# A change to a kernel

A Trainium2 kernel in Tile for eight cores. Each change is traced through the code before it is run; then its result is given, and at the end why.

## The inputs

From the reference program:

~~~python
D_MODEL = 1024
BATCH = 1
SEQ = 1024
DEPTH = 2
GRID_W = 64
CTX_LEN = 256
N_MIXERS = 2
MIXER_MLA = 0
MIXER_CONV = 1
N_HEADS = 8
QK_NOPE = 128
QK_ROPE = 64
V_HEAD = 128
Q_LORA = 256
KV_LORA = 128
CONV_W = 3
D_FF = ((8 * D_MODEL + 3 * 256 - 1) // (3 * 256)) * 256
ROPE_THETA = 10000.0
NORM_EPS = 1e-6
Q_BLOCK = 128
ATTN_SCALE = 1.0 / math.sqrt(QK_NOPE + QK_ROPE)
N_MLA_LAYERS = (DEPTH + N_MIXERS - 1) // N_MIXERS
N_CONV_LAYERS = DEPTH // N_MIXERS
kernel_name = "hybrid_mla_shortconv_dit_block"
_drawn_inputs = setup_float32
def setup_float32(seed: int = 0) -> dict:
    key = jax.random.key(0)
    ks = jax.random.split(key, 24)
    f32 = jnp.float32
    def nrm(k, shape, scale):
        return jax.random.normal(k, shape, f32) * scale
    def gain(k, shape):
        return 1.0 + 0.02 * jax.random.normal(k, shape, f32)
    d = D_MODEL
    return {
        "x": nrm(ks[0], (BATCH, SEQ, d), 1.0),
        "c": nrm(ks[1], (BATCH, d), 1.0),
        "ctx": nrm(ks[2], (BATCH, CTX_LEN, d), 1.0),
        "c_ctx": nrm(ks[3], (d,), 1.0),
        "ada_w": nrm(ks[4], (DEPTH, d, 6 * d), 0.5 * d ** -0.5),
        "ada_b": nrm(ks[5], (DEPTH, 6 * d), 0.02),
        "norm_mix": gain(ks[6], (DEPTH, d)),
        "norm_ffn": gain(ks[7], (DEPTH, d)),
        "mla_w_dq": nrm(ks[8], (N_MLA_LAYERS, d, Q_LORA), d ** -0.5),
        "mla_q_norm": gain(ks[9], (N_MLA_LAYERS, Q_LORA)),
        "mla_w_uq": nrm(ks[10], (N_MLA_LAYERS, Q_LORA, N_HEADS * (QK_NOPE + QK_ROPE)), Q_LORA ** -0.5),
        "mla_w_dkv": nrm(ks[11], (N_MLA_LAYERS, d, KV_LORA + QK_ROPE), d ** -0.5),
        "mla_kv_norm": gain(ks[12], (N_MLA_LAYERS, KV_LORA)),
        "mla_w_ukv": nrm(ks[13], (N_MLA_LAYERS, KV_LORA, N_HEADS * (QK_NOPE + V_HEAD)), KV_LORA ** -0.5),
        "mla_w_o": nrm(ks[14], (N_MLA_LAYERS, N_HEADS * V_HEAD, d), (N_HEADS * V_HEAD) ** -0.5),
        "conv_w_in": nrm(ks[15], (N_CONV_LAYERS, d, 3 * d), d ** -0.5),
        "conv_w": nrm(ks[16], (N_CONV_LAYERS, CONV_W, d), CONV_W ** -0.5),
        "conv_w_out": nrm(ks[17], (N_CONV_LAYERS, d, d), d ** -0.5),
        "ffn_w_gate": nrm(ks[18], (DEPTH, d, D_FF), d ** -0.5),
        "ffn_w_up": nrm(ks[19], (DEPTH, d, D_FF), d ** -0.5),
        "ffn_w_down": nrm(ks[20], (DEPTH, D_FF, d), D_FF ** -0.5),
        "final_norm": gain(ks[21], (d,)),
    }
def setup_float32(seed=0):
    import zlib
    import numpy as np
    out = dict(_drawn_inputs(seed))
    spreads = {}
    factors = {'ctx': 6.91,
     'norm_mix': 4.946,
     'norm_ffn': 6.331,
     'mla_q_norm': 8.0,
     'mla_kv_norm': 8.0,
     'final_norm': 2.752}
    for name, (base, spread) in spreads.items():
        noise = np.random.default_rng([zlib.crc32(name.encode()), seed]).standard_normal(out[name].shape)
        drawn = base * np.exp(spread * noise) if base else spread * noise
        out[name] = __import__('jax').numpy.asarray(drawn.astype(out[name].dtype))
    for name, factor in factors.items():
        out[name] = (out[name] * factor).astype(out[name].dtype)
    return out
def setup_inputs():
    return {k: jnp.asarray(v).astype(jnp.bfloat16) for k, v in setup_float32(0).items()}
~~~

## The kernel

This version passes the check below. Parts that the changes do not touch are left out, as marked.

~~~python
import math
import numpy as np
from concourse import bass, mybir
from concourse.masks import make_identity
from concourse.replica_groups import (
    PhysicalAddress,
    get_dma_mask_from_physical,
    logical_to_physical_core_id,
)
A8 = ("core_a", "core_b", "hbm")
DT = mybir.dt
F32, BF, HF = DT.float32, DT.bfloat16, DT.float16
ALU = mybir.AluOpType
AF = mybir.ActivationFunctionType
AX = mybir.AxisListType
PSUM = bass.MemoryType.PSUM
D, T, C, H, FF = 1024, 128, 32, 8, 2816
TC = T + C
NKEY = 8 * TC
SCALE = 1.0 / math.sqrt(192.0)
EPS = 1e-6
GROUPS = [list(range(8))]
def input_shard_spec():
    return {
        "x": (None, A8, None),
        "ctx": (None, A8, None),
        "c": (None, A8),
        "c_ctx": (A8,),
        "ada_w": (None, A8, None),
        "ffn_w_gate": (None, None, "hbm"),
        "ffn_w_up": (None, None, "hbm"),
        "ffn_w_down": (None, "hbm", None),
    }
# ... lines 34 to 44 left out
        ks = np.concatenate([sr, np.zeros((64, 32))], 1)
# ... lines 46 to 49 left out
def kernel(tc, ins, outs):
# ... lines 51 to 54 left out
    SYNC = mybir.DependencyInfo(mybir.DependencyClass.Sync, mybir.DependencyReason.DATA)
    def after(dma, other):
        tc.add_manual_dep(dma.ins, other.ins.name, SYNC, reason="order of DMA queue")
    with ExitStack() as es:
# ... lines 59 to 61 left out
        wk = es.enter_context(tc.sbuf_pool(name="wk", bufs=2))
        wk1 = es.enter_context(tc.sbuf_pool(name="wk1", bufs=1))
# ... lines 64 to 66 left out
        cc2 = const.tile([128, 2], BF, name="cc2")
        aw0 = early.tile([128, 2048], BF, name="aw0")
        xrow = early.tile([128, 1024], BF, name="xrow")
        crow = early.tile([32, 1024], BF, name="crow")
        prmA = early.tile([96, 128], BF, name="prmA")
        prmB = early.tile([67, 128], BF, name="prmB")
        wdkv = early.tile([128, 8, 192], BF, name="wdkv")
        tab = early.tile([128, 448], HF, name="tab")
        wdq = early.tile([128, 8, 256], BF, name="wdq")
        wuq = early.tile([128, 2, 1536], BF, name="wuq")
        wukv = early.tile([128, 2048], BF, name="wukv")
# ... lines 78 to 88 left out
        ev0 = early.tile([128, 9, 32], F32, name="ev0")
        ev1 = acts.tile([128, 8, 32], F32, name="ev1")
        kvall = acts.tile([128, 2, 8, TC], HF, name="kvall")
# ... lines 92 to 95 left out
        idn = const.tile([128, 128], BF, name="idn")
        make_identity(nc, idn[:])
        ones = const.tile([128, 128], BF, name="ones")
        nc.vector.memset(ones[:], 1.0)
        zeros = const.tile([128, 512], BF, name="zeros")
        nc.vector.memset(zeros[:], 0.0)
        eps = const.tile([128, 1], F32, name="eps")
        nc.vector.memset(eps[:], EPS)
        idh = const.tile([128, 128], HF, name="idh")
        nc.vector.tensor_copy(out=idh[:], in_=idn[:])
        ssx = early.tile([128, 4], F32, name="ssx")
        nc.vector.memset(ssx[:], 1.0)
        for o_, n_, src in (
            (42, 1, ins["mla_kv_norm"][:, :]),
            (40, 2, ins["mla_q_norm"].rearrange("l (n p) -> (l n) p", p=128)),
            (16, 16, ins["norm_ffn"].rearrange("l (n p) -> (l n) p", p=128)),
            (43, 24, ins["conv_w"][0].rearrange("w (n p) -> (w n) p", p=128)),
            (32, 8, ins["final_norm"].rearrange("(n p) -> n p", p=128)),
        ):
            nc.gpsimd.dma_start(out=prmB[o_ : o_ + n_, :], in_=src)
        colA = const.tile([128, 96], F32, name="colA")
        colB = const.tile([128, 67], F32, name="colB")
        mod0 = const.tile([128, 16, 2], F32, name="mod0")
        mod1 = const.tile([128, 80], F32, name="mod1")
# ... lines 120 to 122 left out
        cvd = const.tile([128, 24, 128], BF, name="cvd")
        loads = []
        def chunk(src, nk, ncol):
            t = ws.tile([128, 4096], BF, name="wst", tag="wst")
            v = t[:, 0 : nk * ncol].rearrange("p (k n) -> p k n", k=nk)
            d = nc.sync.dma_start(out=v, in_=src)
            if len(loads) >= 3:
                after(d, loads[-3])
            loads.append(d)
            return v
        def rstd_of(ss_ps, n, width):
            lnv = wk.tile([128, 160], F32, name="lnv", tag="lnv")
            nc.scalar.activation(lnv[:, 0:width], ss_ps, AF.Ln, bias=eps[:], scale=1.0 / n)
            r = wk.tile([128, 160], F32, name="rstd", tag="rstd")
            nc.scalar.activation(r[:, 0:width], lnv[:, 0:width], AF.Exp, scale=-0.5)
            return r[:, 0:width]
        GRP = ((0, 4), (4, 6), (6, 8))
        sq = wk1.tile([128, 8, T], BF, name="sq")
        xa = wk1.tile([128, 8, T], F32, name="xa")
        def update(x_out, x_in, y, a, b, gate, A):
            for n in range(a, b):
                nc.vector.scalar_tensor_tensor(
                    out=x_out[:, n, :], in0=y(n), scalar=gate[:, n : n + 1], in1=x_in[:, n, :], op0=ALU.mult, op1=ALU.add
                )
            for n in range(a, b, 2):
                nc.scalar.activation(sq[:, n : n + 2, :], x_out[:, n : n + 2, :], AF.Square)
            if A is not None:
                for n in range(a, b):
                    eng = nc.gpsimd if n < 4 else nc.vector
                    eng.tensor_scalar(
                        out=xa[:, n, :], in0=x_out[:, n, :], scalar1=A[:, n : n + 1], scalar2=None, op0=ALU.mult
                    )
        NORM_ORDER = (0, 1, 4, 5, 6, 2, 3, 7)
        def normed(dst, Bcol, gap=None):
            ss = bank(5)
            for k in range(8):
                if k == 6 and gap is not None:
                    gap(0)
                nc.tensor.matmul(ss[:, 0:T], lhsT=ones[:], rhs=sq[:, k, :], start=k == 0, stop=k == 7)
            if gap is not None:
                gap(1)
            busy(4, 3)
            r = rstd_of(ss[:, 0:T], D, T)
            xr = wk1.tile([128, 8, T], F32, name="xr", tag="xr")
            def mul(k):
                nc.vector.tensor_tensor(
                    out=xr[:, k : k + 2, :], in0=xa[:, k : k + 2, :], in1=r.unsqueeze(1).to_broadcast([128, 2, T]), op=ALU.mult
                )
            def add(k):
                nc.vector.tensor_tensor(
                    out=dst[:, k : k + 2, :], in0=xr[:, k : k + 2, :],
                    in1=Bcol[:, k : k + 2].unsqueeze(2).to_broadcast([128, 2, T]), op=ALU.add,
                )
            mul(0)
            add(0)
            mul(4)
            mul(6)
            mul(2)
            add(2)
            for k in range(4, 8):
                nc.scalar.activation(dst[:, k, :], xr[:, k, :], AF.Identity, bias=Bcol[:, k : k + 1])
        def opened(i):
            p_ = bank(i)
            nc.tensor.matmul(p_[:], lhsT=idn[:], rhs=zeros[:], start=True, stop=False, skip_group_check=True)
            return p_
        def first_tiles(ws_, ps_, src):
            for k in NORM_ORDER:
                for w_, p_ in zip(ws_, ps_):
                    for j in range(4):
                        nc.tensor.matmul(
                            p_[:, j * 128 : j * 128 + 128], lhsT=w_[:, k, j * 128 : j * 128 + 128], rhs=src[:, k, :],
                            start=False, stop=k == NORM_ORDER[7], skip_group_check=True,
                        )
        xc = acts.tile([128, 8, T], BF, name="xc")
        xA = acts.tile([128, 8, T], F32, name="xA")
        qabs = acts.tile([128, 8, T], HF, name="qabs")
        qr2 = acts.tile([128, 8, T], HF, name="qr2")
        ckvk = acts.tile([128, 10, 128], HF, name="ckvk")
        oT = acts.tile([128, 8, 128], HF, name="oT")
        qsc = const.tile([128, 2], F32, name="qsc")
        ps = es.enter_context(tc.tile_pool(name="ps", bufs=1, space=PSUM))
        def bank(i, dt=F32):
            return ps.tile(
                [128, 2048 // mybir.dt.size(dt)], dt, name=f"b{i}", tag=f"b{i}_{mybir.dt.size(dt)}", offset=i * 2048
            )
        def busy(n, i, w=512):
            p_ = bank(i)
            for _ in range(n):
                nc.tensor.matmul(p_[:, 0:w], lhsT=ones[:], rhs=zeros[:, 0:w], start=True, stop=True)
        if True:
            ce = early.tile([128, 2], F32, name="ce")
            nc.scalar.activation(ce[:], cc2[:], AF.Exp, scale=-1.0)
            nc.vector.tensor_scalar(out=ce[:], in0=ce[:], scalar1=1.0, scalar2=None, op0=ALU.add)
            cr = early.tile([128, 2], F32, name="cr")
            nc.vector.reciprocal(out=cr[:], in_=ce[:])
            cs = early.tile([128, 2], F32, name="cs")
            nc.vector.tensor_tensor(out=cs[:], in0=cc2[:], in1=cr[:], op=ALU.mult)
            c4 = const.tile([128, 2, 2], BF, name="c4")
# ... lines 221 to 230 left out
            snd0 = early.tile([128, 32], F32, name="snd0")
# ... lines 232 to 250 left out
            sqj = early.tile([128, 512], BF, name="sqj")
            sqv = early.tile([128, 512], BF, name="sqv")
            lnx = early.tile([128, 2], F32, name="lnx")
            rx = early.tile([128, 2], F32, name="rx")
            xs = early.tile([128, 1024], HF, name="xs")
            cs_ = early.tile([32, 1024], HF, name="cs_")
            def squares_a(row, n_, c_):
                nc.scalar.activation(sqj[0:n_, :], row[:, 0:512], AF.Square, accum_out=ssx[0:n_, c_ : c_ + 1])
            def squares_v(row, n_, c_):
                nc.vector.scalar_tensor_tensor(
                    out=sqv[0:n_, :], in0=row[:, 512:1024], scalar=1.0, in1=row[:, 512:1024], op0=ALU.mult, op1=ALU.mult,
                    accum_out=ssx[0:n_, c_ + 2 : c_ + 3],
                )
            def total(n_, c_):
                nc.vector.tensor_tensor(
                    out=ssx[0:n_, c_ : c_ + 1], in0=ssx[0:n_, c_ : c_ + 1], in1=ssx[0:n_, c_ + 2 : c_ + 3], op=ALU.add
                )
            def rows_rstd(n_, c_):
                o_ = lnx[0:n_, c_ : c_ + 1]
                nc.scalar.activation(o_, ssx[0:n_, c_ : c_ + 1], AF.Ln, bias=eps[0:n_, :], scale=1.0 / D)
                nc.scalar.activation(rx[0:n_, c_ : c_ + 1], o_, AF.Exp, scale=-0.5)
# ... lines 272 to 296 left out
            XR = [bank(0, HF), bank(1, HF)]
# ... lines 298 to 311 left out
            A0 = early.tile([128, 8, 2], F32, name="A0")
# ... lines 313 to 315 left out
            h0 = early.tile([128, 8, TC], HF, name="h0")
            xcr = early.tile([128, 8, 32], F32, name="xcr")
            def h0_tile(k):
                src = XR[k > 2][:, k * 128 : k * 128 + 128]
                if k < 3:
                    nc.vector.tensor_scalar(
                        out=h0[:, k, 0:T], in0=src, scalar1=A0[:, k, 0:1], scalar2=mod0[:, k, 0:1],
                        op0=ALU.mult, op1=ALU.add,
                    )
                else:
                    nc.scalar.activation(h0[:, k, 0:T], src, AF.Identity, bias=mod0[:, k, 0:1], scale=A0[:, k, 0:1])
# ... lines 327 to 334 left out
            wkr = early.tile([128, 8, 2, 128], BF, name="wkr")
# ... lines 336 to 347 left out
            KO = (3, 4, 0, 5, 1, 6, 2, 7)
            pq = opened(7)[:, 0:256].rearrange("p (j t) -> p j t", j=2)
            def q_latent(ks):
                for k in ks:
                    for j in range(2):
                        nc.tensor.matmul(
                            pq[:, j, :], lhsT=wdq[:, k, j * 128 : j * 128 + 128], rhs=h0[:, k, 0:T],
                            start=False, stop=k == KO[7], skip_group_check=True,
                        )
# ... lines 357 to 360 left out
            sqk = wk.tile([128, 160], BF, name="sqk", tag="sqk")
# ... lines 362 to 371 left out
            kvs = early.tile([128, 2, TC], HF, name="kvs")
            t1 = wk.tile([128, 160], F32, name="t1", tag="t1")
            nc.vector.tensor_tensor(out=t1[:], in0=pk[1], in1=tab[:, 0:160], op=ALU.mult)
            t2 = wk.tile([128, 160], F32, name="t2", tag="t2")
# ... lines 376 to 380 left out
            qa = early.tile([128, 2, 128], HF, name="qa")
# ... lines 382 to 395 left out
            wukT = early.tile([128, 8, 128], BF, name="wukT")
# ... lines 397 to 400 left out
            wqr = early.tile([128, 2, 8, 128], BF, name="wqr")
# ... lines 402 to 415 left out
            fdg = const.tile([128, 8, 128], F32, name="fdg")
# ... lines 417 to 420 left out
            qn = [wk.tile([128, 512], HF, name="qn", tag="qn") for _ in range(2)]
            def q_nope(g, p_):
                for i in range(4):
                    h = g * 4 + i
                    for j in range(2):
                        nc.tensor.matmul(
                            p_[:, i * 128 : i * 128 + 128], lhsT=wuq[:, j, h * 192 : h * 192 + 128], rhs=qa[:, j, :],
                            start=j == 0, stop=j == 1,
                        )
                nc.scalar.copy(out=qn[g][:], in_=p_[:])
            def q_rope(g, p_):
                for i in range(4):
                    for j in range(2):
# ... lines 434 to 442 left out
                )
            def q_absorb(g, p_):
                for i in range(4):
                    nc.tensor.matmul(
                        p_[:, i * 128 : i * 128 + 128], lhsT=wukT[:, g * 4 + i, :], rhs=qn[g][:, i * 128 : i * 128 + 128],
                        start=True, stop=True,
                    )
                nc.scalar.copy(out=qabs[:, g * 4 : g * 4 + 4, :].rearrange("p i t -> p (i t)"), in_=p_[:])
            sqq = wk.tile([128, 2, 128], BF, name="sqq", tag="sqq")
# ... lines 452 to 464 left out
        if True:
            kvT = kvall[:, 0].rearrange("p r t -> p (r t)")
            krT = kvall[:, 1].rearrange("p r t -> p (r t)")
            olq = acts.tile([128, 8, 128], HF, name="olq")
            olT = acts.tile([128, 8, 128], HF, name="olT")
            S, nm, prob, rl, pT, l_, Yb = {}, {}, {}, {}, {}, {}, {}
            def score(h):
                S[h] = ps.tile([128, 1536], F32, name="S", tag=f"S{h % 2}", offset=(h % 2) * 6144)
                for a, n in ((0, 512), (512, 512), (1024, 256)):
                    nc.tensor.matmul(S[h][:, a : a + n], lhsT=qabs[:, h, :], rhs=kvT[:, a : a + n], start=True, stop=False)
                    nc.tensor.matmul(S[h][:, a : a + n], lhsT=qr2[:, h, :], rhs=krT[:, a : a + n], start=False, stop=True)
            def maxi(h):
                mx = wk.tile([128, 1], F32, name="mx", tag="mx")
                nc.vector.tensor_reduce(out=mx[:], in_=S[h][:, 0:NKEY], axis=AX.X, op=ALU.max)
                nm[h] = wk.tile([128, 1], F32, name="nm", tag="nm")
                nc.vector.tensor_scalar(out=nm[h][:], in0=mx[:], scalar1=qsc[:, 1:2], scalar2=None, op0=ALU.mult)
            def expo(h):
                prob[h] = wk.tile([128, NKEY], HF, name="prob", tag="prob")
                l_[h] = wk.tile([128, 1], F32, name="l", tag="l", bufs=4)
                nc.scalar.activation(
                    prob[h][:], S[h][:, 0:NKEY], AF.Exp, bias=nm[h][:], scale=qsc[:, 0:1], accum_out=l_[h][:]
                )
            def trans(h):
                X = bank(6, HF)
                for i in range(8):
                    nc.tensor.transpose(X[:, i * 128 : i * 128 + 128], prob[h][:, i * 128 : i * 128 + 128], idh[:])
                Yb[h] = bank(7, HF)
                for i in range(2):
                    c0 = 1024 + i * 128
                    nc.tensor.transpose(Yb[h][:, i * 128 : i * 128 + 128], prob[h][:, c0 : c0 + 128], idh[:])
                pT[h] = wk.tile([128, 10, 128], HF, name="pT", tag="pT")
                pf = pT[h][:].rearrange("p a b -> p (a b)")
                nc.vector.tensor_copy(out=pf[:, 0:1024], in_=X[:])
                nc.scalar.copy(out=pf[:, 1024:1280], in_=Yb[h][:, 0:256])
                rl[h] = wk.tile([128, 1], F32, name="rl", tag="rl", bufs=3)
                nc.vector.reciprocal(out=rl[h][:], in_=l_[h][:])
            def pv(h):
                o_ = Yb[h][:, 512:768].bitcast(F32)
                for i in range(10):
                    nc.tensor.matmul(o_, lhsT=pT[h][:, i, :], rhs=ckvk[:, i, :], start=i == 0, stop=i == 9)
                nc.scalar.activation(olq[:, h, :], o_, AF.Identity, scale=rl[h][:])
            def values_a(a, b, pz):
                for h in range(a, b):
                    nc.tensor.transpose(pz[:, (h - a) * 128 : (h - a) * 128 + 128], olq[:, h, :], idh[:])
                nc.vector.tensor_copy(
                    out=olT[:, a:b, :].rearrange("p i t -> p (i t)"), in_=pz[:, 0 : (b - a) * 128]
                )
            def values_b(a, b, po):
                for h in range(a, b):
                    nc.tensor.matmul(
                        po[:, (h - a) * 128 : (h - a) * 128 + 128], lhsT=wukv[:, h * 256 + 128 : h * 256 + 256],
                        rhs=olT[:, h, :], start=True, stop=True,
                    )
                nc.scalar.copy(out=oT[:, a:b, :].rearrange("p i t -> p (i t)"), in_=po[:, 0 : (b - a) * 128])
            score(0)
            maxi(0)
            for tag, a, n in ((6, 0, 8), (7, 8, 2)):
                pz = bank(tag, HF)
                for i in range(n):
                    nc.tensor.transpose(pz[:, i * 128 : i * 128 + 128], kvT[:, (a + i) * 128 : (a + i) * 128 + 128], idh[:])
                nc.scalar.copy(out=ckvk[:, a : a + n, :].rearrange("p a b -> p (a b)"), in_=pz[:, 0 : n * 128])
            score(1)
            expo(0)
            snd1 = acts.tile([128, 80], F32, name="snd1")
            def ada2(dst, a, b, o_=0):
                for n in range(a, b):
                    nc.tensor.matmul(
                        dst[:, (n - o_) * 2 : (n - o_) * 2 + 2],
                        lhsT=aw1[n // 32][:, 0, (n % 32) * 128 : (n % 32) * 128 + 128],
                        rhs=c4f[:, 0:2], start=True, stop=True,
                    )
            GI = (0, 0, 0, 0, 1, 1, 2, 2)
            def wo_y(n):
                c0 = (n - GRP[GI[n]][0]) * 128
                return B_[GI[n]][:, c0 : c0 + 128]
            def wo_part(k0, k1, ns):
                for n in ns:
                    for k in range(k0, k1):
                        nc.tensor.matmul(
                            wo_y(n), lhsT=wo[k // 4][:, k % 4, n * 128 : n * 128 + 128],
                            rhs=oT[:, k, :], start=False, stop=k == 7, skip_group_check=True,
                        )
            A_ = bank(7)
            ada2(A_, 0, 32)
            maxi(1)
            nc.vector.tensor_reduce(
                out=snd1[:, 0:32], in_=A_[:, 0:64].rearrange("p (n b) -> p n b", b=2), axis=AX.X, op=ALU.add
            )
            inc = cc.remote_dma_broadcast_einops(
                ev1[:], snd1[:, 0:32], remote_sem=cc.sems[2], repeat="R p f -> S p R f"
            )
            cc.wait_inc(cc.sems[2], inc, acquire=[ev1[:]])
            for j in range(8):
# ... lines 558 to 561 left out
                    expo(j + 1)
                if j == 6:
                    B_ = [opened(2)]
                if j == 7:
                    wo_part(0, 4, range(0, 3))
                if j > 0:
                    pv(j - 1)
                if j == 6:
                    values_a(0, 4, bank(0, HF))
                trans(j)
                if j == 6:
                    values_b(0, 4, bank(1))
            wo_part(0, 4, range(3, 4))
            B_ += [opened(3), opened(4)]
            values_a(4, 7, bank(0, HF))
            wo_part(0, 4, range(4, 5))
            pv(7)
            values_b(4, 7, bank(1))
            wo_part(0, 4, range(5, 7))
            values_a(7, 8, bank(0, HF))
            wo_part(0, 4, range(7, 8))
            wo_part(4, 7, range(0, 1))
            values_b(7, 8, bank(1))
            wo_part(4, 7, range(1, 5))
            nc.vector.tensor_reduce(out=mod1[:, 0:32], in_=ev1[:].rearrange("p r f -> p f r"), axis=AX.X, op=ALU.add)
            nc.vector.tensor_tensor(out=mod1[:, 0:32], in0=mod1[:, 0:32], in1=colA[:, 16:48], op=ALU.add)
            g1 = [mod1[:, 0:8], mod1[:, 48:56]]
            sh2 = [mod1[:, 8:16], mod1[:, 56:64]]
            g2 = [mod1[:, 24:32], mod1[:, 72:80]]
            sh1_1 = mod1[:, 32:40]
            Affn = const.tile([128, 2, 8], F32, name="Affn")
            Amix = const.tile([128, 8], F32, name="Amix")
            def acol(dst, s, w_):
                nc.vector.scalar_tensor_tensor(out=dst, in0=s, scalar=1.0, in1=w_, op0=ALU.add, op1=ALU.mult)
            acol(Affn[:, 0, :], mod1[:, 16:24], nffn[0])
            for a, b in GRP:
                wo_part(4, 7, range(max(a, 5), b))
                wo_part(7, 8, range(a, b))
                update(xA, xc, wo_y, a, b, g1[0], Affn[:, 0, :])
        es3.close()
        es2.close()
        late = es.enter_context(tc.sbuf_pool(name="late", bufs=1, reuse_waits="tile"))
        def proj(wch, src, a, b, tag):
            y = bank(tag)
            for n in range(a, b):
                for k in range(8):
                    nc.tensor.matmul(
                        y[:, (n - a) * 128 : (n - a) * 128 + 128],
                        lhsT=wch[k // 4][:, k % 4, n * 128 : n * 128 + 128],
                        rhs=src[:, k, :],
                        start=k == 0,
                        stop=k == 7,
                    )
            return y
        es4 = es.enter_context(ExitStack())
        hP = [late.tile([128, 8, T], BF, name=f"hP{i}") for i in range(2)]
        prt = [late.tile([128, 8, T], BF, name=f"prt{i}") for i in range(2)]
        ebuf = late.tile([128, 10, 16], BF, name="ebuf")
        ev2 = late.tile([128, 8, 48], F32, name="ev2")
# ... lines 621 to 627 left out
        sem_h, sem_p, sem_e = cc.sems[0:2], cc.sems[2:6], cc.sems[6]
        def to_partner(dst, src, sem):
            for arm in tc.SwitchCoreId([mybir.EngineType.Pool], n=128):
                phys = logical_to_physical_core_id(arm.logical ^ 1, arm.node_id_4, trn_type="TRN2")
                pa = PhysicalAddress.from_phys(phys)
                cc.remote_dma(
                    dst,
                    src,
                    remote_sem=sem,
                    pid=pa.pnc,
                    routing_id=pa.rid,
                    dma_engine_mask=get_dma_mask_from_physical(arm.pa.phys, phys),
                )
            cc.wait_inc(sem, 16, acquire=[dst])
        GN = (4, 4, 3)
        fin = late.tile([128, 8, 1024], BF, name="fin")
        def ffn(i, xT, A_next, gap=None):
            wgr = ins["ffn_w_gate"][i].rearrange("(k p) n -> p k n", p=128)
            wur = ins["ffn_w_up"][i].rearrange("(k p) n -> p k n", p=128)
            wdr = ins["ffn_w_down"][i].rearrange("(k p) n -> p k n", p=128)
            hT = wk1.tile([128, 8, T], BF, name="hT", tag="hT")
            w = []
            for g in range(3):
                cols = slice(g * 512, g * 512 + GN[g] * 128)
                w.append((chunk(wgr[:, :, cols], 8, GN[g] * 128), chunk(wur[:, :, cols], 8, GN[g] * 128)))
            cd = [chunk(wdr[:, g * 4 : g * 4 + GN[g], :], GN[g], 1024) for g in range(3)]
            p0 = [opened(6), opened(7)]
            normed(hT, sh2[i], gap)
            nc.scalar.preload_act_table_set("silu_and_others")
            to_partner(hP[i][:], hT[:], sem_h[i])
            if i == 0:
                inc = cc.remote_dma_broadcast_einops(
                    ev2[:], snd1[:, 32:80], remote_sem=cc.sems[7], repeat="R p f -> S p R f"
                )
                cc.wait_inc(cc.sems[7], inc, acquire=[ev2[:]])
                nc.gpsimd.memset(fin[:], 0.0)
            first_tiles(w[0], p0, hT)
            aT = late.tile([128, 2, 11, T], BF, name="aT", tag="aT")
            flip = False
            for g, half in ((0, 0), (1, 0), (0, 1), (1, 1), (2, 1), (2, 0)):
                n = GN[g]
                src = hP[i] if half else hT
                if g == 0 and half == 0:
                    pg, pu = p0
                else:
                    flip = not flip
                    pg, pu = (bank(0), bank(1)) if flip else (bank(6), bank(7))
                    for w_, p_ in zip(w[g], (pg, pu)):
                        for j in range(n):
                            for k in range(8):
                                nc.tensor.matmul(
                                    p_[:, j * 128 : j * 128 + 128],
                                    lhsT=w_[:, k, j * 128 : j * 128 + 128],
                                    rhs=src[:, k, :],
                                    start=k == 0,
                                    stop=k == 7,
                                )
                sg = wk.tile([128, 512], BF, name="sg", tag="sg")
                nc.scalar.activation(sg[:, 0 : n * 128], pg[:, 0 : n * 128], AF.Silu)
                nc.vector.tensor_tensor(
                    out=aT[:, half, g * 4 : g * 4 + n, :].rearrange("p a b -> p (a b)"),
                    in0=pu[:, 0 : n * 128],
                    in1=sg[:, 0 : n * 128],
                    op=ALU.mult,
                )
            nc.scalar.preload_act_table_set("natural_log_exp_and_others")
            if i == 0:
                nc.vector.tensor_reduce(
                    out=mod1[:, 32:80], in_=ev2[:].rearrange("p r f -> p f r"), axis=AX.X, op=ALU.add
                )
                nc.vector.tensor_tensor(out=mod1[:, 32:80], in0=mod1[:, 32:80], in1=colA[:, 48:96], op=ALU.add)
                acol(Affn[:, 1, :], mod1[:, 64:72], nffn[1])
                acol(Amix[:], mod1[:, 40:48], nmix[1])
            def down(half, n0, n1, tag):
                y = bank(tag)
                for d in range(n0, n1):
                    for k in range(11):
                        nc.tensor.matmul(
                            y[:, (d - n0) * 128 : (d - n0) * 128 + 128],
                            lhsT=cd[k // 4][:, k % 4, d * 128 : d * 128 + 128],
                            rhs=aT[:, half, k, :],
                            start=k == 0,
                            stop=k == 10,
                        )
                return y
            yb = late.tile([128, 8, T], BF, name="yb", tag="yb")
            for p in range(2):
                y = down(1, p * 4, p * 4 + 4, 3 + p)
                yp = yb[:, p * 4 : p * 4 + 4, :].rearrange("p a b -> p (a b)")
                if p:
                    nc.vector.tensor_copy(out=yp, in_=y[:])
                else:
                    nc.scalar.copy(out=yp, in_=y[:])
                to_partner(prt[i][:, p * 4 : p * 4 + 4, :], yb[:, p * 4 : p * 4 + 4, :], sem_p[i * 2 + p])
            for d in range(8):
                nc.vector.scalar_tensor_tensor(
                    out=xT[:, d, :], in0=prt[i][:, d, :], scalar=g2[i][:, d : d + 1], in1=xT[:, d, :],
                    op0=ALU.mult, op1=ALU.add,
                )
            for (a, b), t in zip(GRP, (2, 3, 4)):
                y = down(0, a, b, t)
                update(xT, xT, lambda n: y[:, (n - a) * 128 : (n - a) * 128 + 128], a, b, g2[i], A_next)
        p2 = []
        def mods1(part):
            if part == 0:
                p2.append(bank(1))
                ada2(p2[0], 32, 50, 32)
            else:
                ada2(p2[0], 50, 80, 32)
                nc.vector.tensor_reduce(
                    out=snd1[:, 32:80], in_=p2[0][:, 0:96].rearrange("p (n b) -> p n b", b=2), axis=AX.X, op=ALU.add
                )
        ffn(0, xA, Amix, mods1)
        hT = wk1.tile([128, 8, T], BF, name="hT", tag="hT")
        wir = ins["conv_w_in"][0].rearrange("(k p) n -> p k n", p=128)
        pid_v = nc.vector.partition_id()
        z = late.tile([128, 8, 130], BF, name="z")
        nc.vector.memset(ebuf[:, 0, :], 0.0)
        nc.vector.memset(ebuf[:, 9, :], 0.0)
        bt = late.tile([128, 8, 128], BF, name="bt")
        def mm_in(c_, tag):
            p_ = bank(tag)[:].rearrange("p (j t) -> p j t", j=4)
            for j in range(4):
                for k in range(8):
                    nc.tensor.matmul(
                        p_[:, j, :], lhsT=c_[:, k, j * 128 : j * 128 + 128], rhs=hT[:, k, :], start=k == 0, stop=k == 7
                    )
            return p_
        cw = [
            (chunk(wir[:, :, 1024 + g * 512 : 1536 + g * 512], 8, 512), chunk(wir[:, :, 2048 + g * 512 : 2560 + g * 512], 8, 512))
            for g in range(2)
        ]
        cb = [chunk(wir[:, :, g * 512 : g * 512 + 512], 8, 512) for g in range(2)]
        wcr = ins["conv_w_out"][0].rearrange("(k p) n -> p k n", p=128)
        wc = [chunk(wcr[:, j * 4 : j * 4 + 4, :], 4, 1024) for j in range(2)]
        p0 = [opened(0), opened(1)]
        normed(hT, sh1_1)
        first_tiles(cw[0], p0, hT)
        for g in range(2):
            if g:
                p_c, p_x = mm_in(cw[1][0], 6), mm_in(cw[1][1], 7)
            else:
                p_c, p_x = (p_[:].rearrange("p (j t) -> p j t", j=4) for p_ in p0)
            ct = wk1.tile([128, 4, 128], F32, name="ct", tag="ct")
            nc.scalar.copy(out=ct[:], in_=p_c)
            nc.vector.tensor_tensor(out=z[:, g * 4 : g * 4 + 4, 1:129], in0=p_x, in1=ct[:], op=ALU.mult)
        esnd = late.tile([128, 2, 8], BF, name="esnd")
        nc.vector.tensor_copy(out=esnd[:, 0, :], in_=z[:, :, 1])
        nc.vector.tensor_copy(out=esnd[:, 1, :], in_=z[:, :, 128])
# ... lines 777 to 780 left out
        for g in range(2):
            p_b = mm_in(cb[g], g)
            nc.scalar.copy(out=bt[:, g * 4 : g * 4 + 4, :], in_=p_b)
        gate2 = nc.vector.tensor_copy(
            out=z[:, :, 0:1], in_=ebuf[:, bass.ds(pid_v, 1), 8:16].rearrange("p o k -> p k o")
# ... lines 786 to 789 left out
        uT = late.tile([128, 8, 128], BF, name="uT")
        for g in range(2):
# ... lines 792 to 801 left out
            nc.vector.tensor_tensor(
                out=uT[:, g * 4 : g * 4 + 4, :], in0=p_u, in1=bt[:, g * 4 : g * 4 + 4, :], op=ALU.mult
            )
        for (a, b), t in zip(GRP, (2, 3, 4)):
            y = proj(wc, uT, a, b, t)
            update(xA, xA, lambda n: y[:, (n - a) * 128 : (n - a) * 128 + 128], a, b, g1[1], Affn[:, 1, :])
        n_loads = len(loads)
        ffn(1, xA, None)
        after(loads[n_loads], gate2)
        es4.close()
        ysb = late.tile([128, 1024], BF, name="ysb")
        pieces = ((0, 2), (2, 4), (4, 6), (6, 8))
        cc = es.enter_context(tc.collective(replica_groups=GROUPS, shared_outs=[fin[:]], sems=len(pieces)))
        OB = (bank(0), bank(1), bank(6))
        ss = bank(5)
        for b_, (a, b) in enumerate(GRP):
            for k in range(a, b):
                if k == 6:
                    for i in range(6):
                        nc.tensor.matmul(ss[:, 0:1], lhsT=sq[:, i, :], rhs=ones[:, 0:1], start=i == 0, stop=False)
                nc.tensor.matmul(
                    OB[b_][:, (k - a) * 128 : (k - a) * 128 + 128], lhsT=xA[:, k, :], rhs=fdg[:, k, :], start=True, stop=True
                )
                if k == 6:
                    for i in range(6, 8):
                        nc.tensor.matmul(ss[:, 0:1], lhsT=sq[:, i, :], rhs=ones[:, 0:1], start=False, stop=i == 7)
        r = rstd_of(ss[:, 0:1], D, 1)
        for p_, (a, b) in enumerate(pieces):
            src = OB[(0, 0, 1, 2)[p_]][:, (256 if p_ == 1 else 0) :][:, 0:256]
# ... lines 831 to 839 left out
                def phys_of(r_):
                    return logical_to_physical_core_id(arm.logical - rank + r_, arm.node_id_4, trn_type="TRN2")
                def mask(r_):
                    return get_dma_mask_from_physical(phys_of(r_), phys_of(0))
# ... lines 844 to 857 left out
~~~

## The check

Each version is built for the chip and then run in the instruction-level simulator with its race detector on. The run must end, and the outputs must be finite and agree with the reference within bounds. A version can fail by a data race, a semaphore race, a deadlock, NaN or inf, wrong values, a read of memory that it has not written, or a refusal by the build. The simulator fills memory that was never written with NaN and refuses most reads of bytes that still belong to an earlier tile. Tile gives a tile its slot at its first write; tiles of one tag take their slots in the order in which the code first writes them, while other ready work may be reordered; a deadlock over slots is found when the kernel is built.

## Change 1, to the kernel above

~~~diff
--- before.py
+++ after.py
@@ -138,61 +138,74 @@
             return r[:, 0:width]
         GRP = ((0, 4), (4, 6), (6, 8))
         sq = wk1.tile([128, 8, T], BF, name="sq")
-        xa = wk1.tile([128, 8, T], F32, name="xa")
-        def update(x_out, x_in, y, a, b, gate, A):
+        xab = wk1.tile([128, 8, 130], BF, name="xab")
+        def update(x_out, x_in, y, a, b, gate, A, B):
+            if a == 0 and A is not None:
+                nc.vector.tensor_copy(out=xab[:, :, 128], in_=B)
             for n in range(a, b):
                 nc.vector.scalar_tensor_tensor(
                     out=x_out[:, n, :], in0=y(n), scalar=gate[:, n : n + 1], in1=x_in[:, n, :], op0=ALU.mult, op1=ALU.add
                 )
             for n in range(a, b, 2):
+                if a == 0 and A is not None:
+                    nc.gpsimd.tensor_scalar(
+                        out=xab[:, n, 0:128], in0=x_out[:, n, :], scalar1=A[:, n : n + 1], scalar2=None, op0=ALU.mult
+                    )
+                    nc.scalar.activation(
+                        xab[:, n + 1, 0:128], x_out[:, n + 1, :], AF.Identity, scale=A[:, n + 1 : n + 2]
+                    )
                 nc.scalar.activation(sq[:, n : n + 2, :], x_out[:, n : n + 2, :], AF.Square)
-            if A is not None:
+            if a > 0 and A is not None:
                 for n in range(a, b):
-                    eng = nc.gpsimd if n < 4 else nc.vector
-                    eng.tensor_scalar(
-                        out=xa[:, n, :], in0=x_out[:, n, :], scalar1=A[:, n : n + 1], scalar2=None, op0=ALU.mult
-                    )
-        NORM_ORDER = (0, 1, 4, 5, 6, 2, 3, 7)
-        def normed(dst, Bcol, gap=None):
+                    nc.vector.tensor_scalar(
+                        out=xab[:, n, 0:128], in0=x_out[:, n, :], scalar1=A[:, n : n + 1], scalar2=None, op0=ALU.mult
+                    )
+        FAST = (1, 0, 3, 2, 4, 5, 6, 7)
+        def normed(dst, x, A, B, ws_, ps_):
             ss = bank(5)
-            for k in range(8):
-                if k == 6 and gap is not None:
-                    gap(0)
-                nc.tensor.matmul(ss[:, 0:T], lhsT=ones[:], rhs=sq[:, k, :], start=k == 0, stop=k == 7)
-            if gap is not None:
-                gap(1)
-            busy(4, 3)
+            def sums(ks):
+                for k in ks:
+                    nc.tensor.matmul(ss[:, 0:T], lhsT=ones[:], rhs=sq[:, k, :], start=k == 0, stop=k == 7)
+            sums(range(4))
+            for i, k in enumerate(FAST):
+                for w_, p_ in zip(ws_, ps_):
+                    for j in range(3):
+                        nc.tensor.matmul(
+                            p_[:, j * 129 : j * 129 + 129], lhsT=w_[:, k, j * 128 : j * 128 + 128], rhs=xab[:, k, 0:129],
+                            start=False, stop=i == 7, skip_group_check=True,
+                        )
+                if i == 3:
+                    sums(range(4, 8))
             r = rstd_of(ss[:, 0:T], D, T)
             xr = wk1.tile([128, 8, T], F32, name="xr", tag="xr")
-            def mul(k):
-                nc.vector.tensor_tensor(
-                    out=xr[:, k : k + 2, :], in0=xa[:, k : k + 2, :], in1=r.unsqueeze(1).to_broadcast([128, 2, T]), op=ALU.mult
-                )
-            def add(k):
-                nc.vector.tensor_tensor(
-                    out=dst[:, k : k + 2, :], in0=xr[:, k : k + 2, :],
-                    in1=Bcol[:, k : k + 2].unsqueeze(2).to_broadcast([128, 2, T]), op=ALU.add,
-                )
-            mul(0)
-            add(0)
-            mul(4)
-            mul(6)
-            mul(2)
-            add(2)
-            for k in range(4, 8):
-                nc.scalar.activation(dst[:, k, :], xr[:, k, :], AF.Identity, bias=Bcol[:, k : k + 1])
+            for k in range(8):
+                nc.vector.scalar_tensor_tensor(
+                    out=xr[:, k, :], in0=x[:, k, :], scalar=A[:, k : k + 1], in1=r, op0=ALU.mult, op1=ALU.mult
+                )
+                nc.scalar.activation(dst[:, k, :], xr[:, k, :], AF.Identity, bias=B[:, k : k + 1])
+            return r
+        def unscaled(p_, r, tag):
+            v = p_[:, 0:387].rearrange("p (j t) -> p j t", t=129)
+            t = wk1.tile([128, 3, T], F32, name=tag, tag=tag)
+            b_ = wk1.tile([128, 3], F32, name=tag + "b", tag=tag + "b")
+            nc.vector.tensor_tensor(
+                out=t[:], in0=v[:, :, 0:128], in1=r.unsqueeze(1).to_broadcast([128, 3, T]), op=ALU.mult
+            )
+            nc.vector.tensor_copy(out=b_[:], in_=v[:, :, 128])
+            return t, b_
         def opened(i):
             p_ = bank(i)
             nc.tensor.matmul(p_[:], lhsT=idn[:], rhs=zeros[:], start=True, stop=False, skip_group_check=True)
             return p_
-        def first_tiles(ws_, ps_, src):
-            for k in NORM_ORDER:
-                for w_, p_ in zip(ws_, ps_):
-                    for j in range(4):
-                        nc.tensor.matmul(
-                            p_[:, j * 128 : j * 128 + 128], lhsT=w_[:, k, j * 128 : j * 128 + 128], rhs=src[:, k, :],
-                            start=False, stop=k == NORM_ORDER[7], skip_group_check=True,
-                        )
+        def first_tiles(outs_, src):
+            for k in range(8):
+                for o_, w_, j in outs_:
+                    nc.tensor.matmul(
+                        o_, lhsT=w_[:, k, j * 128 : j * 128 + 128], rhs=src[:, k, :],
+                        start=False, stop=k == 7, skip_group_check=True,
+                    )
+        def cols(p_, j):
+            return p_[:, j * 128 : j * 128 + 128]
         xc = acts.tile([128, 8, T], BF, name="xc")
         xA = acts.tile([128, 8, T], F32, name="xA")
         qabs = acts.tile([128, 8, T], HF, name="qabs")
@@ -503,6 +516,8 @@
                 for i in range(10):
                     nc.tensor.matmul(o_, lhsT=pT[h][:, i, :], rhs=ckvk[:, i, :], start=i == 0, stop=i == 9)
                 nc.scalar.activation(olq[:, h, :], o_, AF.Identity, scale=rl[h][:])
+            def half0():
+                return ps.tile([128, 512], HF, name="half0", tag="half0", offset=0)
             def values_a(a, b, pz):
                 for h in range(a, b):
                     nc.tensor.transpose(pz[:, (h - a) * 128 : (h - a) * 128 + 128], olq[:, h, :], idh[:])
@@ -562,23 +577,26 @@
                     expo(j + 1)
                 if j == 6:
                     B_ = [opened(2)]
+                    p2 = ps.tile([128, 128], F32, name="p2", tag="p2", offset=1024)
+                    ada2(p2, 32, 48, 32)
                 if j == 7:
+                    ada2(p2, 48, 64, 32)
                     wo_part(0, 4, range(0, 3))
                 if j > 0:
                     pv(j - 1)
                 if j == 6:
-                    values_a(0, 4, bank(0, HF))
+                    values_a(0, 4, half0())
                 trans(j)
                 if j == 6:
                     values_b(0, 4, bank(1))
             wo_part(0, 4, range(3, 4))
             B_ += [opened(3), opened(4)]
-            values_a(4, 7, bank(0, HF))
+            values_a(4, 7, half0())
             wo_part(0, 4, range(4, 5))
             pv(7)
             values_b(4, 7, bank(1))
             wo_part(0, 4, range(5, 7))
-            values_a(7, 8, bank(0, HF))
+            values_a(7, 8, half0())
             wo_part(0, 4, range(7, 8))
             wo_part(4, 7, range(0, 1))
             values_b(7, 8, bank(1))
@@ -597,7 +615,7 @@
             for a, b in GRP:
                 wo_part(4, 7, range(max(a, 5), b))
                 wo_part(7, 8, range(a, b))
-                update(xA, xc, wo_y, a, b, g1[0], Affn[:, 0, :])
+                update(xA, xc, wo_y, a, b, g1[0], Affn[:, 0, :], sh2[0])
         es3.close()
         es2.close()
         late = es.enter_context(tc.sbuf_pool(name="late", bufs=1, reuse_waits="tile"))
@@ -639,20 +657,26 @@
                     dma_engine_mask=get_dma_mask_from_physical(arm.pa.phys, phys),
                 )
             cc.wait_inc(sem, 16, acquire=[dst])
-        GN = (4, 4, 3)
+        GN, GS = (3, 4, 4), (0, 3, 7)
         fin = late.tile([128, 8, 1024], BF, name="fin")
-        def ffn(i, xT, A_next, gap=None):
+        def ffn(i, xT, A_next, B_next):
             wgr = ins["ffn_w_gate"][i].rearrange("(k p) n -> p k n", p=128)
             wur = ins["ffn_w_up"][i].rearrange("(k p) n -> p k n", p=128)
             wdr = ins["ffn_w_down"][i].rearrange("(k p) n -> p k n", p=128)
             hT = wk1.tile([128, 8, T], BF, name="hT", tag="hT")
             w = []
             for g in range(3):
-                cols = slice(g * 512, g * 512 + GN[g] * 128)
-                w.append((chunk(wgr[:, :, cols], 8, GN[g] * 128), chunk(wur[:, :, cols], 8, GN[g] * 128)))
-            cd = [chunk(wdr[:, g * 4 : g * 4 + GN[g], :], GN[g], 1024) for g in range(3)]
+                cs = slice(GS[g] * 128, (GS[g] + GN[g]) * 128)
+                w.append((chunk(wgr[:, :, cs], 8, GN[g] * 128), chunk(wur[:, :, cs], 8, GN[g] * 128)))
+            cd = [chunk(wdr[:, g * 4 : min(g * 4 + 4, 11), :], min(4, 11 - g * 4), 1024) for g in range(3)]
             p0 = [opened(6), opened(7)]
-            normed(hT, sh2[i], gap)
+            r = normed(hT, xT, Affn[:, i, :], sh2[i], w[0], p0)
+            p1 = [opened(0), opened(1)]
+            if i == 0:
+                ada2(p2, 64, 80, 32)
+                nc.vector.tensor_reduce(
+                    out=snd1[:, 32:80], in_=p2[:, 0:96].rearrange("p (n b) -> p n b", b=2), axis=AX.X, op=ALU.add
+                )
             nc.scalar.preload_act_table_set("silu_and_others")
             to_partner(hP[i][:], hT[:], sem_h[i])
             if i == 0:
@@ -661,14 +685,22 @@
                 )
                 cc.wait_inc(cc.sems[7], inc, acquire=[ev2[:]])
                 nc.gpsimd.memset(fin[:], 0.0)
-            first_tiles(w[0], p0, hT)
+            first_tiles([(cols(p1[a], j), w[1][a], j) for a in range(2) for j in range(4)], hT)
             aT = late.tile([128, 2, 11, T], BF, name="aT", tag="aT")
-            flip = False
-            for g, half in ((0, 0), (1, 0), (0, 1), (1, 1), (2, 1), (2, 0)):
+            tg, bg = unscaled(p0[0], r, "tg")
+            tu, bu = unscaled(p0[1], r, "tu")
+            sg = wk.tile([128, 512], BF, name="sg", tag="sg")
+            for j in range(3):
+                nc.scalar.activation(cols(sg, j), tg[:, j, :], AF.Silu, bias=bg[:, j : j + 1])
+                nc.vector.scalar_tensor_tensor(
+                    out=aT[:, 0, j, :], in0=tu[:, j, :], scalar=bu[:, j : j + 1], in1=cols(sg, j), op0=ALU.add, op1=ALU.mult
+                )
+            flip = True
+            for g, half in ((1, 0), (0, 1), (1, 1), (2, 1), (2, 0)):
                 n = GN[g]
                 src = hP[i] if half else hT
-                if g == 0 and half == 0:
-                    pg, pu = p0
+                if g == 1 and half == 0:
+                    pg, pu = p1
                 else:
                     flip = not flip
                     pg, pu = (bank(0), bank(1)) if flip else (bank(6), bank(7))
@@ -685,7 +717,7 @@
                 sg = wk.tile([128, 512], BF, name="sg", tag="sg")
                 nc.scalar.activation(sg[:, 0 : n * 128], pg[:, 0 : n * 128], AF.Silu)
                 nc.vector.tensor_tensor(
-                    out=aT[:, half, g * 4 : g * 4 + n, :].rearrange("p a b -> p (a b)"),
+                    out=aT[:, half, GS[g] : GS[g] + n, :].rearrange("p a b -> p (a b)"),
                     in0=pu[:, 0 : n * 128],
                     in1=sg[:, 0 : n * 128],
                     op=ALU.mult,
@@ -726,18 +758,8 @@
                 )
             for (a, b), t in zip(GRP, (2, 3, 4)):
                 y = down(0, a, b, t)
-                update(xT, xT, lambda n: y[:, (n - a) * 128 : (n - a) * 128 + 128], a, b, g2[i], A_next)
-        p2 = []
-        def mods1(part):
-            if part == 0:
-                p2.append(bank(1))
-                ada2(p2[0], 32, 50, 32)
-            else:
-                ada2(p2[0], 50, 80, 32)
-                nc.vector.tensor_reduce(
-                    out=snd1[:, 32:80], in_=p2[0][:, 0:96].rearrange("p (n b) -> p n b", b=2), axis=AX.X, op=ALU.add
-                )
-        ffn(0, xA, Amix, mods1)
+                update(xT, xT, lambda n: y[:, (n - a) * 128 : (n - a) * 128 + 128], a, b, g2[i], A_next, B_next)
+        ffn(0, xA, Amix, sh1_1)
         hT = wk1.tile([128, 8, T], BF, name="hT", tag="hT")
         wir = ins["conv_w_in"][0].rearrange("(k p) n -> p k n", p=128)
         pid_v = nc.vector.partition_id()
@@ -761,16 +783,27 @@
         wcr = ins["conv_w_out"][0].rearrange("(k p) n -> p k n", p=128)
         wc = [chunk(wcr[:, j * 4 : j * 4 + 4, :], 4, 1024) for j in range(2)]
         p0 = [opened(0), opened(1)]
-        normed(hT, sh1_1)
-        first_tiles(cw[0], p0, hT)
-        for g in range(2):
-            if g:
-                p_c, p_x = mm_in(cw[1][0], 6), mm_in(cw[1][1], 7)
-            else:
-                p_c, p_x = (p_[:].rearrange("p (j t) -> p j t", j=4) for p_ in p0)
-            ct = wk1.tile([128, 4, 128], F32, name="ct", tag="ct")
-            nc.scalar.copy(out=ct[:], in_=p_c)
-            nc.vector.tensor_tensor(out=z[:, g * 4 : g * 4 + 4, 1:129], in0=p_x, in1=ct[:], op=ALU.mult)
+        r = normed(hT, xA, Amix, sh1_1, cw[0], p0)
+        q = [opened(6), opened(7), opened(3)]
+        first_tiles(
+            [(cols(q[0], a), cw[0][a], 3) for a in range(2)]
+            + [(cols(q[1 + a], j), cw[1][a], j) for a in range(2) for j in range(4)],
+            hT,
+        )
+        tg, bg = unscaled(p0[0], r, "tg")
+        tu, bu = unscaled(p0[1], r, "tu")
+        ct = wk1.tile([128, 4, 128], F32, name="ct", tag="ct")
+        for j in range(3):
+            nc.scalar.activation(ct[:, j, :], tg[:, j, :], AF.Identity, bias=bg[:, j : j + 1])
+            nc.vector.scalar_tensor_tensor(
+                out=z[:, j, 1:129], in0=tu[:, j, :], scalar=bu[:, j : j + 1], in1=ct[:, j, :], op0=ALU.add, op1=ALU.mult
+            )
+        nc.scalar.copy(out=ct[:, 3, :], in_=cols(q[0], 0))
+        nc.vector.tensor_tensor(out=z[:, 3, 1:129], in0=cols(q[0], 1), in1=ct[:, 3, :], op=ALU.mult)
+        ct = wk1.tile([128, 4, 128], F32, name="ct", tag="ct")
+        p_c, p_x = (p_[:].rearrange("p (j t) -> p j t", j=4) for p_ in q[1:])
+        nc.scalar.copy(out=ct[:], in_=p_c)
+        nc.vector.tensor_tensor(out=z[:, 4:8, 1:129], in0=p_x, in1=ct[:], op=ALU.mult)
         esnd = late.tile([128, 2, 8], BF, name="esnd")
         nc.vector.tensor_copy(out=esnd[:, 0, :], in_=z[:, :, 1])
         nc.vector.tensor_copy(out=esnd[:, 1, :], in_=z[:, :, 128])
@@ -804,9 +837,9 @@
             )
         for (a, b), t in zip(GRP, (2, 3, 4)):
             y = proj(wc, uT, a, b, t)
-            update(xA, xA, lambda n: y[:, (n - a) * 128 : (n - a) * 128 + 128], a, b, g1[1], Affn[:, 1, :])
+            update(xA, xA, lambda n: y[:, (n - a) * 128 : (n - a) * 128 + 128], a, b, g1[1], Affn[:, 1, :], sh2[1])
         n_loads = len(loads)
-        ffn(1, xA, None)
+        ffn(1, xA, None, None)
         after(loads[n_loads], gate2)
         es4.close()
         ysb = late.tile([128, 1024], BF, name="ysb")
~~~

### Trace

1. The hunks, in order.
 - `xa` (F32) becomes `xab` [128,8,130] BF. `update` gains `B` and writes `xab[:, :, 128]`.
 - `normed` multiplies the unnormalised `xab` by the weights into `ps_`, 3 × 129 columns per bank, and returns `r`. `unscaled`, `cols` and a new `first_tiles` appear, and `busy(4, 3)` goes from `normed`.
 - `half0()` is a PSUM tile at offset 0, 1024 bytes, and replaces `bank(0, HF)` in `values_a`.
 - `p2` is a PSUM tile at offset 1024, 512 bytes. Its `ada2` calls move to j == 6, j == 7 and `ffn(0)`.
 - `ffn`: `GN` = (3,4,4), `GS` = (0,3,7), `p1 = [opened(0), opened(1)]`, `mods1` removed.
 - The convolution uses banks 0, 1 and then 6, 7, 3. Callers pass `B`.

2. Is the algebra of `normed` kept? The old operand was h = x·A·r + B, and `r` depends only on the token, because `ones` sums `sq` over partitions. So Wᵀh = r·Wᵀ(xA) + WᵀB. Column 128 of each 129-column group holds WᵀB. For j = 0, 1, 2 the groups are 0..128, 129..257 and 258..386, and `p_[:, 0:387]` covers them. The bank has 512 fp32 columns, and `opened` sets the bits of all 512. The rounding to BF moves from h to xA and B, which is of the same relative size. This closes.

3. Who writes `xab` before the matmuls? On the a == 0 call, n = 0 and 2 write tiles 0, 2 on GpSimd and 1, 3 on ScalarE. The calls (4,6) and (6,8) write 4..7 on VectorE. Column 128 comes from `tensor_copy(out=xab[:, :, 128], in_=B)`; column 129 is never read, since `rhs=xab[:, k, 0:129]`. GpSimd reads `x_out`, which is SBUF, so no PSUM operand reaches it.

4. Is each `B` ready? For the first call, `sh2[0]` is `mod1[:, 8:16]`, written by the reduction and the add of `mod1[:, 0:32]` above it. `sh1_1` is `mod1[:, 32:40]`, written in `ffn(0)` before its closing `update`. `sh2[1]` is `mod1[:, 56:64]`, written there too. `Amix` and `Affn[:, 1, :]` are set by `acol` there too. Closed.

5. FFN indices. Widths 384, 512, 512 at columns 0, 384, 896 end at 1408 = 11 · 128. `cd` still has 4, 4, 3 rows, which matches `cd[k // 4][:, k % 4]`. `aT` is filled at 0..2, 3..6 and 7..10. With `flip = True` the banks run p1, (6,7), (0,1), (6,7), (0,1). `r` is one of two `rstd` slots, and no other `rstd_of` falls before `unscaled`. `sg`, `tg` and `tu` are read after their writes.

6. Convolution. `q[0]` columns 0 and 1 hold gate and input of tile 3; `q[1]` and `q[2]` hold tiles 4..7 of the two streams. `z[:, 0:3]`, `z[:, 3]` and `z[:, 4:8]` are all written. The second `ct` waits for the readers of the first under one slot. Correct.

7. SBUF space. 4096 bytes of `xa` go; 2080 + 2 · 1536 and two small tiles come, so growth is a little over 1 KiB. The total cannot be formed from the printed lines.

8. `p2` contents. (n − 32)·2 puts n = 32 at 0, 48 at 32, 64 at 64 and 79 at 94..95, and the reduction reads 0:96. Each `ada2` matmul has `start=True, stop=True`, so the transposes into `half0` clearing the bank's bits damage no sum. The bytes are disjoint: 0..1023 against 1024..1535.

9. Can `p2` and bank 0 in `ffn(0)` deadlock? `p1 = [opened(0), opened(1)]` is written before `ada2(p2, 64, 80, 32)` and the reduction, and `bank(0)` covers `p2`'s bytes. So `opened(0)` must wait for the release of `p2`, which follows that reduction. Those `ada2` calls need only `aw1`, `c4f` and `p2`; the reduction needs only `p2` and `snd1`. By data, nothing leads back to `opened(0)`. There is no cycle of data, provided the scheduler does pass the blocked matmul.

10. Do the two live tiles of bank 0 meet on two engines? `half0` and `p2` are both live from j == 6. At j == 6, `values_a(0, 4, half0())` ends with a VectorE `tensor_copy` from `pz`, bank 0. At j == 7 TensorE runs `ada2(p2, 48, 64, 32)` into bank 0, same partitions. The Trainium skill's PSUM page says that a TensorE write and a VectorE read in one bank and quadrant collide even at disjoint columns.

11. What orders that pair? In written order `values_b(0, 4, bank(1))` stands between, and its `rhs=olT[:, h, :]` waits for the copy; a TensorE stream kept in that order would be safe. But `ada2(p2, 48, 64, 32)` depends on neither `olT` nor `half0`. It is ready while `values_b` waits; a scheduler free to reorder TensorE could place it before it, beside the copy. Dependencies between engines are kept per tile, and same-bank serialisation holds within one tensor; here there are two.

12. The reverse pair. If all `ada2` calls move up, the VectorE reduction of `p2[:, 0:96]` can stand beside the transposes of `values_a(4, 7, half0())` or `values_a(7, 8, half0())` in bank 0. No semaphore joins those either. The reordering that step 9 needs is the reordering that opens this gap. In the old code `bank(0, HF)` filled the bank alone and `p2` sat in bank 1 later, after attention, so no two live tiles shared a bank.

13. Semaphores: `to_partner` and the broadcast keep their order, counts and targets. `snd1[:, 32:80]` is still reduced before the broadcast reads it. No count changes.

14. Weighing. The arithmetic, the indices and the operands close. The remaining exposure is bank 0 shared by `half0` and `p2`, ordered only by position on TensorE; it depends on the schedule. A slot deadlock ranks below it, since step 9 finds no cycle of data. Should the schedule keep written order around `values_b`, the wait on `olT` closes the nearest pair and the version could pass. The forecast is a PSUM bank conflict, held with moderate confidence.

Verdict before the run: it fails with a data race (chance of passing: 43 in 100).

### Result

The version was refused by the build.

~~~text
AssertionError: offset=1024 for "p2" in pool "ps" must be at least 0 and a multiple of 2048, the PSUM bank size
~~~

## Trying a fix

The message rejects `p2`: offset 1024 in pool `ps` is not a multiple of 2048, the bank size. The change set it off with `tag="p2", offset=1024`, meant to sit above the 1024 bytes of `half0` in bank 0. The repair here gives both areas one bank-sized tile. `bank(0, HF)` has 1024 two-byte columns: 0:512 serve `half0`, and 512:768 seen as F32 give the 128 columns of `p2`, as `Yb` does in bank 7. Same-bank accesses then belong to one tensor. No other printed offset breaks the rule. `opened(0)` in `ffn` claims those bytes, so it belongs after the reduction of `p2`. The helper `cols` also takes a name that the old `ffn` used for a slice; a left-out line likely rebinds it, so it is renamed.

~~~diff
--- before.py
+++ after.py
@@ -205,5 +205,5 @@
                         start=False, stop=k == 7, skip_group_check=True,
                     )
-        def cols(p_, j):
+        def cols128(p_, j):
             return p_[:, j * 128 : j * 128 + 128]
         xc = acts.tile([128, 8, T], BF, name="xc")
@@ -518,5 +518,5 @@
                 nc.scalar.activation(olq[:, h, :], o_, AF.Identity, scale=rl[h][:])
             def half0():
-                return ps.tile([128, 512], HF, name="half0", tag="half0", offset=0)
+                return Z0[:, 0:512]
             def values_a(a, b, pz):
                 for h in range(a, b):
@@ -578,5 +578,6 @@
                 if j == 6:
                     B_ = [opened(2)]
-                    p2 = ps.tile([128, 128], F32, name="p2", tag="p2", offset=1024)
+                    Z0 = bank(0, HF)
+                    p2 = Z0[:, 512:768].bitcast(F32)
                     ada2(p2, 32, 48, 32)
                 if j == 7:
@@ -672,5 +673,4 @@
             p0 = [opened(6), opened(7)]
             r = normed(hT, xT, Affn[:, i, :], sh2[i], w[0], p0)
-            p1 = [opened(0), opened(1)]
             if i == 0:
                 ada2(p2, 64, 80, 32)
@@ -678,4 +678,5 @@
                     out=snd1[:, 32:80], in_=p2[:, 0:96].rearrange("p (n b) -> p n b", b=2), axis=AX.X, op=ALU.add
                 )
+            p1 = [opened(0), opened(1)]
             nc.scalar.preload_act_table_set("silu_and_others")
             to_partner(hP[i][:], hT[:], sem_h[i])
@@ -686,5 +687,5 @@
                 cc.wait_inc(cc.sems[7], inc, acquire=[ev2[:]])
                 nc.gpsimd.memset(fin[:], 0.0)
-            first_tiles([(cols(p1[a], j), w[1][a], j) for a in range(2) for j in range(4)], hT)
+            first_tiles([(cols128(p1[a], j), w[1][a], j) for a in range(2) for j in range(4)], hT)
             aT = late.tile([128, 2, 11, T], BF, name="aT", tag="aT")
             tg, bg = unscaled(p0[0], r, "tg")
@@ -692,7 +693,7 @@
             sg = wk.tile([128, 512], BF, name="sg", tag="sg")
             for j in range(3):
-                nc.scalar.activation(cols(sg, j), tg[:, j, :], AF.Silu, bias=bg[:, j : j + 1])
+                nc.scalar.activation(cols128(sg, j), tg[:, j, :], AF.Silu, bias=bg[:, j : j + 1])
                 nc.vector.scalar_tensor_tensor(
-                    out=aT[:, 0, j, :], in0=tu[:, j, :], scalar=bu[:, j : j + 1], in1=cols(sg, j), op0=ALU.add, op1=ALU.mult
+                    out=aT[:, 0, j, :], in0=tu[:, j, :], scalar=bu[:, j : j + 1], in1=cols128(sg, j), op0=ALU.add, op1=ALU.mult
                 )
             flip = True
@@ -787,6 +788,6 @@
         q = [opened(6), opened(7), opened(3)]
         first_tiles(
-            [(cols(q[0], a), cw[0][a], 3) for a in range(2)]
-            + [(cols(q[1 + a], j), cw[1][a], j) for a in range(2) for j in range(4)],
+            [(cols128(q[0], a), cw[0][a], 3) for a in range(2)]
+            + [(cols128(q[1 + a], j), cw[1][a], j) for a in range(2) for j in range(4)],
             hT,
         )
@@ -799,6 +800,6 @@
                 out=z[:, j, 1:129], in0=tu[:, j, :], scalar=bu[:, j : j + 1], in1=ct[:, j, :], op0=ALU.add, op1=ALU.mult
             )
-        nc.scalar.copy(out=ct[:, 3, :], in_=cols(q[0], 0))
-        nc.vector.tensor_tensor(out=z[:, 3, 1:129], in0=cols(q[0], 1), in1=ct[:, 3, :], op=ALU.mult)
+        nc.scalar.copy(out=ct[:, 3, :], in_=cols128(q[0], 0))
+        nc.vector.tensor_tensor(out=z[:, 3, 1:129], in0=cols128(q[0], 1), in1=ct[:, 3, :], op=ALU.mult)
         ct = wk1.tile([128, 4, 128], F32, name="ct", tag="ct")
         p_c, p_x = (p_[:].rearrange("p (j t) -> p j t", j=4) for p_ in q[1:])
~~~

The tile now starts at offset 0, so the refused placement is gone. The 96 used columns fit in 128, and every `ada2` matmul and transpose is complete in itself, so cleared written-bits harm no sum. `opened(0)` follows the reduction and cannot wait on later work. What remains is SBUF growth of a little over 1 KiB against left-out pools, weight slots, and accuracy of the BF `xab`, none of which the build had reached. Chance of passing: 70 in 100.

The patched version passed the check.

The run confirms that the patched version builds and passes; it was not run on a chip. The patch cures the fault: `half0` and `p2` are views of one legal tile. It gives up some freedom: `half0` and `p2` accesses on two engines are kept apart. Moving `opened(0)` adds no wait for the reduction, since it claims the bytes of `p2` in either place. One shared tile is one repair and not the only one: a `p2` with a whole bank of its own, written after attention as in the old code, also meets the rule (not run). That move of `opened(0)` and the rename of `cols`, a guess at left-out lines, were not tested alone.

## Why change 1 failed

A PSUM tile placed by `offset=` must start on a bank boundary, that is, at a non-negative multiple of the bank size. The rule comes from the build's message. Before the change every printed placement obeyed it: `i * 2048` in `bank`, and 0 or 6144 for `S`, which is three banks.

The build refuses this version, so no program exists and nothing reaches a chip.

The trace in hindsight. Step 8 is where the fault was first passed over. Its sentence "The bytes are disjoint: 0..1023 against 1024..1535" is true, but disjoint bytes were taken as enough, and `offset=1024` was never tested against the bank size. The printed code showed the pattern: `offset=i * 2048` and `offset=(h % 2) * 6144` are all whole banks.

Steps 10 to 12 build on that omission. They treat `half0` and `p2` as two live tiles in one bank, a state that the build does not allow to arise; the conflict they forecast was never reached (not run). Step 12 also says that the reordering step 9 needs is the one that opens its gap. They differ: step 9 needs the last `ada2` calls only ahead of `opened(0)`, while step 12 needs them ahead of the transposes of `values_a` as well. Step 14 and the verdict carry the omission of step 8 on: they forecast a data race, while the result was a refusal by the build. In the patched version both areas still share bank 0, but as parts of one tensor, within which accesses by two engines to the same bank are serialised.

Step 9 sees that `opened(0)` is written before the last use of `p2`, then relies on the scheduler passing the blocked matmul. The check says that other ready work may be reordered, which does not prove this; that order was not run. In the patched version the last reader of `p2` precedes `opened(0)`.

The arithmetic of steps 2, 5, 7 and 13 recounts correctly.

To carry over. When a change places a PSUM tile by an explicit `offset=`, check first that the offset is a multiple of 2048, before reasoning about which tiles share a bank.
